# A change to a kernel

A Trainium2 kernel in raw Bass. Each change is traced through the code before it is run; then its result is given, and at the end why.

## The inputs

From the reference program:

~~~python
D_MODEL = 2048
BATCH = 1
SEQ = 256
DEPTH = 1
CHUNK = 128
A_GROUPS = 8
A_WIDTH = 1024
A_GROUP_DIM = A_WIDTH // A_GROUPS
B_HEADS = 8
B_HEAD_DIM = 128
B_WIDTH = B_HEADS * B_HEAD_DIM
Q_BLOCK = 128
N_EXPERTS = 32
TOP_K = 4
D_EXPERT = 512
SWIGLU_LIMIT = 7.0
SWIGLU_ALPHA = 1.702
DEEPNORM_ALPHA = (2.0 * DEPTH) ** 0.25
DEEPNORM_BETA = (8.0 * DEPTH) ** -0.25
LN_EPS = 1e-5
NEG_INF = -1e30
IN_SPLITS = (A_WIDTH, 2 * A_WIDTH, 2 * A_WIDTH + B_WIDTH, 2 * A_WIDTH + 2 * B_WIDTH,
             2 * A_WIDTH + 3 * B_WIDTH, 2 * A_WIDTH + 3 * B_WIDTH + B_HEADS,
             2 * A_WIDTH + 3 * B_WIDTH + B_HEADS + D_MODEL)
IN_COLS = 2 * A_WIDTH + 3 * B_WIDTH + B_HEADS + 2 * D_MODEL
kernel_name = "hybrid_sgu_fox_moe_deepnorm_adaln"
_drawn_inputs = setup_inputs
def setup_inputs(seed: int = 0) -> dict:
    key = jax.random.key(seed)
    ks = jax.random.split(key, 24)
    L, D, E, F = DEPTH, D_MODEL, N_EXPERTS, D_EXPERT
    def nrm(k, shape, scale):
        return jax.random.normal(k, shape, jnp.float32) * scale
    tril = jnp.tril(jnp.ones((CHUNK, CHUNK), jnp.float32))
    return {
        "x": nrm(ks[0], (BATCH, SEQ, D), 1.0),
        "c": nrm(ks[1], (BATCH, D), 1.0),
        "w_ada": nrm(ks[2], (L, D, 6 * D), 0.1 * D ** -0.5),
        "b_ada": nrm(ks[3], (L, 6 * D), 0.02),
        "w_in": nrm(ks[4], (L, D, IN_COLS), D ** -0.5),
        "b_f": 2.0 + nrm(ks[5], (L, B_HEADS), 0.5),
        "sgu_ln_g": 1.0 + nrm(ks[6], (L, A_GROUPS, A_GROUP_DIM), 0.02),
        "spatial_w": tril * nrm(ks[7], (L, A_GROUPS, CHUNK, CHUNK), CHUNK ** -0.5),
        "spatial_b": 1.0 + nrm(ks[8], (L, A_GROUPS, CHUNK), 0.02),
        "w_proj_a": nrm(ks[9], (L, A_WIDTH, D), A_WIDTH ** -0.5),
        "w_proj_b": nrm(ks[10], (L, B_WIDTH, D), B_WIDTH ** -0.5),
        "w_o": nrm(ks[11], (L, D, D), DEEPNORM_BETA * D ** -0.5),
        "ln1_g": 1.0 + nrm(ks[12], (L, D), 0.02),
        "ln1_b": nrm(ks[13], (L, D), 0.02),
        "router_w": nrm(ks[14], (L, D, E), D ** -0.5),
        "router_b": nrm(ks[15], (L, E), 0.01),
        "w_gate": nrm(ks[16], (L, E, D, F), D ** -0.5),
        "b_gate": nrm(ks[17], (L, E, F), 0.02),
        "w_up": nrm(ks[18], (L, E, D, F), D ** -0.5),
        "b_up": nrm(ks[19], (L, E, F), 0.02),
        "w_down": nrm(ks[20], (L, E, F, D), DEEPNORM_BETA * F ** -0.5),
        "b_down": nrm(ks[21], (L, E, D), 0.02),
        "ln2_g": 1.0 + nrm(ks[22], (L, D), 0.02),
        "ln2_b": nrm(ks[23], (L, D), 0.02),
    }
def setup_inputs(seed=0):
    import zlib
    import numpy as np
    out = dict(_drawn_inputs(seed))
    spreads = {}
    factors = {'sgu_ln_g': 5.105,
     'spatial_b': 7.315,
     'router_b': 2.717,
     'b_gate': 8.0,
     'b_up': 8.0,
     'b_down': 6.401,
     'ln2_g': 2.831,
     'ln2_b': 2.879}
    for name, (base, spread) in spreads.items():
        noise = np.random.default_rng([zlib.crc32(name.encode()), seed]).standard_normal(out[name].shape)
        drawn = base * np.exp(spread * noise) if base else spread * noise
        out[name] = __import__('jax').numpy.asarray(drawn.astype(out[name].dtype))
    for name, factor in factors.items():
        out[name] = (out[name] * factor).astype(out[name].dtype)
    return out
~~~

## The kernel

This version passes the check below. Parts that the changes do not touch are left out, as marked.

~~~python
from contextlib import ExitStack
import concourse.bass as bass
from concourse import mybir
F32 = mybir.dt.float32
F32R = mybir.dt.float32r
I32 = mybir.dt.int32
U32 = mybir.dt.uint32
ALU = mybir.AluOpType
ACT = mybir.ActivationFunctionType
AX = mybir.AxisListType
P = 128
D = 2048
SEQ = 256
TB = SEQ // P
KD = D // P
AW = 1024
HEADS = 8
E = 32
TOPK = 4
FE = 512
FC = FE // P
# ... lines 22 to 24 left out
SWI = 1.702
NEG = -1e30
SCALE = P ** -0.5
COLS = 512
SLOTS = 64
OVER = SEQ // SLOTS - 1
EXTRA = 16
TASKS = E + EXTRA
GA = 10
GG = 8
F_COL = GA * COLS
# ... lines 36 to 43 stand in the diff
U_, V_, Q_, K_, VB_ = 0, AW, 2 * AW, 3 * AW, 4 * AW
NADA1 = 2 * KD
NPROJ = D // COLS
def layer(nc, A, mod_dram, out):
    ctx = ExitStack()
    with ctx:
        def sem(name):
            return ctx.enter_context(nc.semaphore(name))
# ... lines 52 to 55 left out
        def place(name, shape, dt=F32, at=None):
            size = 4
            for n in shape[1:]:
                size *= n
            size = (size + 31) // 32 * 32
            if at is None:
                at = cursor[0]
                cursor[0] += size
            assert at + size <= room, (name, at + size, room)
            return nc.alloc_sbuf_tensor_at(name, shape, dt, offset=base + at)
        raw = [place(f"raw{s}", [P, KPU, COLS]) for s in range(RAW_SLOTS)]
        x = place("x", [P, TB, D])
        ident = place("ident", [P, P])
        ones = place("ones", [P, P])
        tri_incl = place("tri_incl", [P, P])
# ... lines 71 to 73 left out
        slot_id = place("slot_id", [P, SLOTS])
# ... lines 75 to 77 left out
        pos1 = place("pos1", [P, TB, TASKS])
# ... lines 79 to 85 left out
        task_i = place("task_i", [1, TASKS], I32)
# ... lines 87 to 110 left out
        o_hT = phase
        o_zA = o_hT + 16 * KB
        o_zG = o_zA + 40 * KB
        o_acc = o_zG + 32 * KB
        o_tmp = o_acc + 32 * KB
# ... lines 116 to 127 left out
        bg_rows = place("bg_rows", [P, P], at=o_acc + 7 * KB)
        bu_rows = place("bu_rows", [P, P], at=o_acc + 8 * KB)
        g1_row, ln1g, ln1b, sc2_row, sh2_row = [
            place(f"row_{n}", [P, D], at=o_zA + i * 8 * KB) for i, n in enumerate(["g1", "ln1g", "ln1b", "sc2", "sh2"])]
        h2 = place("h2", [P, TB, D], at=o_acc)
        h2T = place("h2T", [P, KD, SEQ], at=o_zG + 16 * KB)
        rw = place("rw", [P, KD, E], at=o_tmp)
        bdown = place("bdown", [E, D], at=o_tmp + 4 * KB)
        logit = place("logit", [P, TB, E], at=o_tmp + 2 * KB)
        mask = place("mask", [P, TB, E], at=o_tmp + 2 * KB + 256)
        onehot = place("onehot", [P, E], at=o_tmp + 2 * KB + 512)
        tops = place("tops", [P, 4], at=o_tmp + 2 * KB + 640)
        top = place("top", [P, TB, 8], at=o_tmp + 2 * KB + 768)
        topi = place("topi", [P, TB, 8], U32, at=o_tmp + 2 * KB + 832)
        topf = place("topf", [P, TB, 8], at=o_tmp + 2 * KB + 896)
# ... lines 143 to 149 stand in the diff
        flag96 = place("flag96", [N96, 1], at=o_over + 5 * KB)
        rank96 = place("rank96", [N96, 1], at=o_over + 5 * KB + 32)
# ... lines 152 to 171 stand in the diff
        x_loaded = sem("x_loaded")
        rows_loaded = sem("rows_loaded")
        landed = [sem(f"landed{s}") for s in range(EXP_SLOTS)]
# ... lines 175 to 185 left out
        loads_begun = sem("loads_begun")
# ... lines 187 to 198 left out
        main_used = sem("main_used")
# ... lines 200 to 225 left out
        cols2_done = sem("cols2_done")
# ... lines 227 to 231 left out
        mT_done = sem("mT_done")
        mT_copied = sem("mT_copied")
        row_in = {n: sem(f"in_{n}") for n in ("g1", "ln1g", "ln1b", "sc2", "sh2", "rw", "rb", "bdown", "g2", "ln2g", "ln2b")}
# ... lines 235 to 237 left out
        x1_done = sem("x1_done")
# ... lines 239 to 246 stand in the diff
        mask_done = sem("mask_done")
        pos_done = sem("pos_done")
        comb_done = sem("comb_done")
        combT_done = sem("combT_done")
        combT_copied = sem("combT_copied")
        bias_done = sem("bias_done")
        bias_copied = sem("bias_copied")
# ... lines 254 to 256 left out
        over_ranked = sem("over_ranked")
# ... lines 258 to 262 left out
        tables_done = sem("tables_done")
        hi_ready = sem("hi_ready")
        lo_ready = sem("lo_ready")
        unit_used = sem("unit_used")
# ... lines 267 to 274 stand in the diff
        gate_ready = sem("gate_ready")
        up_ready = sem("up_ready")
        gate_up = sem("gate_up")
        sig_ready = sem("sig_ready")
        act_ready = sem("act_ready")
        y_filled = sem("y_filled")
        selw_ready = sem("selw_ready")
        selwT_done = sem("selwT_done")
        selwT_filled = sem("selwT_filled")
        scattered = sem("scattered")
        scatter_added = sem("scatter_added")
# ... lines 286 to 298 left out
        def gu_unit(e, i):
            w = A["w_gate"] if i % 2 == 0 else A["w_up"]
            r = (i // 2) * KPU * P
            return w[0, e, r:r + KPU * P, :].rearrange("(k p) f -> p k f", p=P)
        def down_unit(e, c):
            return A["w_down"][0, e, c * P:(c + 1) * P, :].rearrange("p (n f) -> p n f", n=KPU)
        def flat(slot):
# ... lines 306 to 311 stand in the diff
        @block.sync
        def _(sp):
            def ada1_load(i, m):
                sp.dma_start(flat(raw[m]), ada_unit(3 * i + m // 2, m % 2)).then_inc(landed[m], 16)
# ... lines 316 to 324 left out
            def mixer_loads(g, gates, ada):
                first = isinstance(g, int) and g == 0
# ... lines 327 to 349 left out
            for n in range(NPROJ):
                for u in range(4):
                    sp.wait_ge(main_used, 4 * (GM + NPROJ + n) + u - 3)
                    sp.dma_start(raw[2 + u][:, :, :], square_unit(A["w_o"], n, u)).then_inc(landed[2 + u], 16)
            def task_load(s, src):
                sp.dma_start(raw[s][:, :, :], src).then_inc(landed[s], 16)
            sp.wait_ge(ada2_done, 4 * KD)
            for i in range(GU):
# ... lines 358 to 396 stand in the diff
                sp.dma_start(dst[:, :], src.partition_broadcast(P)).then_inc(row_in[name], 16)
            for tb in range(TB):
                sp.wait_ge(out_ready, tb + 1)
                sp.dma_start(out[0, tb * P:(tb + 1) * P, :], out_acc[:, tb, :]).then_inc(out_stored, 16)
            sp.wait_ge(out_stored, 16 * TB)
        @block.gpsimd
        def _(pool):
            steps = [0]
            def chain(ins):
                steps[0] += 1
                ins.then_inc(pool_step, 1)
                pool.wait_ge(pool_step, steps[0])
# ... lines 409 to 444 left out
            for name, dst, src in [("g1", g1_row, mod_dram[0:KD, :].rearrange("k c -> (k c)")),
# ... lines 446 to 448 left out
                pool.dma_start(dst[:, :], src.partition_broadcast(P)).then_inc(row_in[name], 16)
            pool.dma_start(rw[:, :, :], A["router_w"][0].rearrange("(k p) e -> p k e", p=P)).then_inc(row_in["rw"], 16)
            pool.dma_start(rb_row[:, :], A["router_b"][0:1, :]).then_inc(row_in["rb"], 16)
            pool.dma_start(bdown[:, :], A["b_down"][0]).then_inc(row_in["bdown"], 16)
            pool.memset(selwT[:, :], 0.0).then_inc(selwT_filled, 1)
            pool.wait_ge(tables_done, 1)
            for n in range(4):
                pool.memset(y[:, n * COLS:(n + 1) * COLS], 0.0).then_inc(y_filled, 1)
        @block.tensor
        def _(pe):
            def T(dst, src, rows=P):
                return pe.transpose(dst, src, ident[0:rows, 0:rows])
# ... lines 461 to 656 left out
            for tb in range(TB):
                last = pe.matmul(bank[0:N96, 3, 0:1], mask96[:, tb, :], ones[:, 0:1], start=(tb == 0), stop=(tb == TB - 1))
            last.then_inc(over_counted, 1)
            pe.wait_ge(comb_done, 2)
# ... lines 661 to 669 stand in the diff
            last.then_inc(over_turned, 1)
# ... lines 671 to 673 left out
            for i in range(2 * TB):
# ... lines 675 to 720 stand in the diff
                    pe.matmul(bank[:, 7 if i % 2 == 0 else 6, :], selwT[:, tb * P:(tb + 1) * P],
                              y[:, n * COLS:(n + 1) * COLS], start=True, stop=True).then_inc(scattered, 1)
            def turn_weights(q):
                pe.wait_ge(selw_ready, q + 1)
# ... lines 725 to 778 stand in the diff
                return act_.activation(dst, src, ACT.Copy, **k)
            act_.dma_start(c_rows[:, :], A["c"][0, :].rearrange("(k p) -> k p", p=P)).then_inc(c_loaded, 16)
            for dst, src in ((bada_rows[:, :], A["b_ada"][0, 0:2 * D].rearrange("(k p) -> k p", p=P)),
# ... lines 782 to 882 left out
            for n in range(NPROJ):
                for b in range(2):
                    act_.wait_ge(mT_done, 2 * n + b + 1)
                    copy(hT[:, 4 * n + 2 * b:4 * n + 2 * b + 2, :], bank[:, 4 * (n % 2) + b, :]).then_inc(mT_copied, 1)
            for tb in range(TB):
                act_.wait_ge(var1, tb + 1)
                act_.activation(rstd[:, tb:tb + 1], mv[:, tb, 1:2], ACT.Sqrt).then_inc(std1, 1)
# ... lines 890 to 965 stand in the diff
        @block.vector
        def _(dve):
            steps = [0]
            def chain(ins):
                steps[0] += 1
                ins.then_inc(dve_step, 1)
                dve.wait_ge(dve_step, steps[0])
# ... lines 973 to 1106 left out
            def norm_stats(t, tb, var):
                for i in range(4):
                    ins = dve.bn_stats(st[:, 4 * tb + i, :], t[:, tb, i * COLS:(i + 1) * COLS])
# ... lines 1110 to 1122 left out
            dve.wait_ge(cols2_done, 1)
            for tb in range(TB):
                for name in ("ln1g", "ln1b", "sc2", "sh2"):
                    dve.wait_ge(row_in[name], 16)
                chain(norm_apply(x, tb, std1, ln1g, ln1b))
# ... lines 1128 to 1136 stand in the diff
                chain(dve.max(top[:, tb, :], logit[:, tb, :]))
                chain(dve.max_index(topi[:, tb, :], top[:, tb, :], logit[:, tb, :]))
                chain(dve.tensor_copy(topf[:, tb, :], topi[:, tb, :]))
                dve.tensor_scalar(tops[:, tb:tb + 1], top[:, tb, 0:1], -1.0, None, ALU.mult).then_inc(top_done, 1)
# ... lines 1141 to 1143 left out
                for i in range(TOPK):
# ... lines 1145 to 1148 left out
                    else:
                        chain(dve.tensor_scalar(onehot[:, :], *hot, None, ALU.is_equal))
                        chain(dve.tensor_tensor(mask[:, tb, :], mask[:, tb, :], onehot[:, :], ALU.add))
                        chain(dve.scalar_tensor_tensor(out=comb[:, tb, 0:E], in0=onehot[:, :], scalar=topw[:, tb, i:i + 1],
# ... lines 1153 to 1158 stand in the diff
                ins = dve.tensor_copy(mask96[:, tb, :].rearrange("p (b e) -> p b e", b=OVER), thrice(mask[:, tb, :]))
            ins.then_inc(over_masked, 1)
            for tb in range(TB):
                ins = dve.tensor_copy(pc96[:, TB + tb, :].rearrange("p (b e) -> p b e", b=OVER), thrice(comb[:, tb, 0:E]))
            ins.then_inc(over_tabled, 1)
            dve.wait_ge(pos_done, 1)
# ... lines 1165 to 1170 stand in the diff
            dve.wait_ge(over_counted, 1)
            dve.tensor_scalar(flag96[:, :], bank[0:N96, 3, 0:1], least96[:, :], None, ALU.is_gt).then_inc(over_flagged, 1)
# ... lines 1173 to 1182 stand in the diff
            dve.tensor_copy(task_i[:, 0:E], expert_id[0:1, :])
            dve.wait_ge(over_spread, 1)
# ... lines 1185 to 1194 stand in the diff
                    for tb in range(TB):
# ... lines 1196 to 1219 stand in the diff
                dve.tensor_tensor(gate_up_T.rearrange("p (c s) -> p c s", s=SLOTS),
                                  bank[:, 6, :].rearrange("p (c s) -> p c s", s=SLOTS), bias, ALU.add).then_inc(biased, 1)
                dve.wait_ge(biased, X + 1)
                dve.tensor_scalar(g, g, LIMIT, None, ALU.min).then_inc(gate_ready, 1)
                dve.tensor_scalar(u, u, LIMIT, -LIMIT, ALU.min, ALU.max).then_inc(up_ready, 1)
                dve.wait_ge(gate_ready, X + 1)
                dve.wait_ge(up_ready, X + 1)
# ... lines 1227 to 1274 stand in the diff
                dve.wait_ge(row_in[name], 16)
            for tb in range(TB):
                o = out_acc[:, tb, :]
# ... lines 1278 to 1299 left out
~~~

## The check

Each version is built for the chip and then run in the instruction-level simulator with its race detector on. The run must end, and the outputs must be finite and agree with the reference within bounds. A version can fail by a data race, a semaphore race, a deadlock, NaN or inf, wrong values, a read of memory that it has not written, or a refusal by the build. The simulator fills memory that was never written with NaN and refuses most reads of bytes that still belong to an earlier tile.

## Change 1, to the kernel above

~~~diff
--- before.py
+++ after.py
@@ -36,8 +36,9 @@
 RAW_SLOTS = 6
 EXP_SLOTS = 8
 HI_SLOTS = 4
-LO_SLOTS = 2
+LO_SLOTS = 4
 GU = 8
+TURN = GU + FC
 KPU = 4
 PAIRS = E // 2
 KB = 1024
@@ -143,7 +144,7 @@
         topw = place("topw", [P, TB, 8], at=o_tmp + 2 * KB + 960)
         combT = place("combT", [E, SEQ], at=o_tmp + 3 * KB)
         N96 = OVER * E
-        o_over = o_acc + 8 * KB
+        o_over = o_hT + 112 * KB
         pc96 = place("pc96", [P, 2 * TB, N96], at=o_over)
         mask96 = place("mask96", [P, TB, N96], at=o_over + 2 * KB)
         pc96T = place("pc96T", [N96, 2 * SEQ], at=o_over + 3 * KB)
@@ -152,20 +153,18 @@
         place96 = place("place96", [N96, EXTRA], at=o_over + 5 * KB + 64)
         n_over = place("n_over", [1, 1], at=o_over + 5 * KB + 128)
         halves = place("halves", [1, EXTRA // 2], at=o_over + 5 * KB + 160)
-        h2hi = place("h2hi", [P, TB, D], F32R, at=o_hT)
         out_acc = place("out_acc", [P, TB, D], at=o_hT + 16 * KB)
         hi = [place(f"hi{s}", [P, KPU, COLS], F32R, at=o_hT + (32 + 8 * s) * KB) for s in range(HI_SLOTS)]
-        lo = [place(f"lo{s}", [P, KPU, COLS], F32R, at=o_hT + (64 + 8 * s) * KB) for s in range(LO_SLOTS)]
-        raw += [place(f"raw{6 + s}", [P, KPU, COLS], at=o_hT + (80 + 8 * s) * KB) for s in range(2)]
-        y = place("y", [P, D], at=o_hT + 96 * KB)
-        h2lo = place("h2lo", [P, TB, D], F32R, at=o_hT + 104 * KB)
+        lo = [place(f"lo{s}", [P, KPU, COLS], F32R, at=o_hT + o * KB) for s, o in enumerate((0, 8, 64, 72))]
+        raw += [place(f"raw{6 + s}", [P, KPU, COLS], at=o_hT + o * KB) for s, o in enumerate((104, 80))]
+        y = place("y", [P, D], at=o_hT + 112 * KB)
         hsel = place("hsel", [P, KD, P], F32R, at=o_hT + 120 * KB)
         gu_sb = place("gu_sb", [P, 2, FE], at=o_hT + 128 * KB)
         gate_up_T = gu_sb[:, 0, :]
-        act = [place(f"act{m}", [P, FC * SLOTS], at=o_hT + (132 + m) * KB) for m in range(2)]
-        sel = place("sel", [P, TB, SLOTS], F32R, at=o_hT + 134 * KB)
-        selw = place("selw", [P, TB, P], at=o_hT + 134 * KB + 512)
-        selwT = place("selwT", [P, SEQ], at=o_hT + 135 * KB + 512)
+        act = place("act", [P, FC * SLOTS], at=o_hT + 132 * KB)
+        sel = place("sel", [P, TB, SLOTS], at=o_hT + 133 * KB)
+        selw = place("selw", [P, TB, P], at=o_hT + 133 * KB + 512)
+        selwT = place("selwT", [P, SEQ], at=o_hT + 134 * KB + 512)
         g2_row, ln2g, ln2b = [place(f"row_{n}", [P, D], at=o_hT + (32 + 8 * i) * KB) for i, n in enumerate(["g2", "ln2g", "ln2b"])]
         bank = ctx.enter_context(nc.psum_tensor("bank", [P, 8, COLS], F32))
         c_loaded = sem("c_loaded")
@@ -239,8 +238,6 @@
         h2_done = sem("h2_done")
         h2T_done = sem("h2T_done")
         h2T_copied = sem("h2T_copied")
-        h2hi_done = sem("h2hi_done")
-        h2lo_done = sem("h2lo_done")
         logit_done = sem("logit_done")
         top_done = sem("top_done")
         topw_done = sem("topw_done")
@@ -267,8 +264,8 @@
         down_used = sem("down_used")
         sel_ready = sem("sel_ready")
         gathered = sem("gathered")
-        hsel_act = sem("hsel_act")
-        hsel_dve = sem("hsel_dve")
+        hsel_hi = sem("hsel_hi")
+        hsel_lo = sem("hsel_lo")
         gu_copied = sem("gu_copied")
         tsum_done = sem("tsum_done")
         biased = sem("biased")
@@ -306,6 +303,14 @@
             return slot[:, :, :].rearrange("p k f -> p (k f)")
         MAIN_FILLS = NADA1 // RAW_SLOTS
         ADA_FILLS = NADA1 // RAW_SLOTS + 1
+        PLAN = {0: (0, 4), 1: (0, 5), 2: (-1, 0), 3: (0, 6), 4: (0, 7), 5: (-1, 1),
+                6: (1, 0), 7: (1, 1), 8: (-1, 2), 9: (1, 2), 10: (1, 3), 11: (-1, 3)}
+        LAST_PLAN = {0: (0, 4), 1: (0, 5), 2: (-1, 0), 3: (0, 6), 4: (0, 7), 5: (-1, 1), 6: (-1, 2), 7: (-1, 3)}
+        TAIL_DOWN = [8, 9, 10, 11]
+        LO_BEHIND = {0: 0, 2: 1, 3: 2, 5: 3, 6: 4, 8: 5, 9: 6, 11: 7}
+        DOWN_BEHIND = {1: -3, 4: -2, 7: -1, 10: 0}
+        def place_of(plan, unit):
+            return [j for j, u in plan.items() if u == unit][0]
         EXP_FILLS = [ADA_FILLS + 2 * KD] * 2 + [MAIN_FILLS + GA + GG + 2 * NPROJ] * 4 + [0] * 2
         GM = GA + GG
         block = ctx.enter_context(nc.Block())
@@ -358,39 +363,40 @@
                 if 2 <= i < RAW_SLOTS:
                     sp.wait_ge(main_used, 4 * (GM + 2 * NPROJ) - RAW_SLOTS + i + 1)
                 if i == RAW_SLOTS:
+                    sp.wait_ge(cols2_done, 1)
+                if i == RAW_SLOTS + 1:
                     sp.wait_ge(logit_done, 1)
-                if i == RAW_SLOTS + 1:
-                    sp.wait_ge(h2lo_done, TB)
                 task_load(i, gu_unit(0, i))
-            def turn_loads(X, m, more=True):
-                if more:
-                    e = sp.value_load(task_i[0:1, bass.ds(X, 1)], min_val=0, max_val=E - 1)
-                e_down = sp.value_load(task_i[0:1, bass.ds(X - 1, 1)], min_val=0, max_val=E - 1)
-                for i in range(GU):
-                    if more:
-                        if i < 4:
-                            sp.wait_ge(lo_ready, X * GU - GU + 4 + i + 1)
-                        else:
-                            sp.wait_ge(down_used, X * FC - FC + (i - 4) + 1)
-                        if i == 0:
-                            sp.sem_inc(loads_begun, 1)
-                        task_load((4 * m + i) % EXP_SLOTS, gu_unit(e, i))
-                for c in range(FC):
-                    if more:
-                        sp.wait_ge(lo_ready, X * GU + c + 1)
-                    elif c == 0:
-                        sp.wait_ge(lo_ready, X * GU)
-                    if c == 0:
+            for i in range(GU // 2):
+                sp.wait_ge(lo_ready, i + 1)
+                task_load(i, gu_unit(1, i))
+            def expert_of(X):
+                return sp.value_load(task_i[0:1, bass.ds(X, 1)], min_val=0, max_val=E - 1)
+            def await_slot(X, j):
+                if j in DOWN_BEHIND:
+                    sp.wait_ge(down_used, X * FC + (DOWN_BEHIND[j] + 1))
+                else:
+                    sp.wait_ge(lo_ready, X * GU + LO_BEHIND[j])
+            def turn_loads(X, m, plan):
+                experts = {k: expert_of(X + k) for k in sorted({k for k, _ in plan.values()})}
+                for j, (k, i) in plan.items():
+                    await_slot(X, j)
+                    if (k == -1 and i == 0) or (k == 1 and i < 2):
                         sp.sem_inc(loads_begun, 1)
-                    task_load((4 * m + c) % EXP_SLOTS, down_unit(e_down, c))
+                    task_load((TURN * (m + 1) + j) % EXP_SLOTS, down_unit(experts[k], i) if k == -1 else gu_unit(experts[k], i))
             sp.wait_ge(tables_done, 1)
             turns = sp.value_load(turns_i[0:1, 0:1], min_val=PAIRS - 1, max_val=PAIRS - 1 + EXTRA // 2)
             with sp.Fori(0, turns) as q:
                 for m in range(2):
-                    turn_loads(q * 2 + (m + 1), m)
+                    turn_loads(q * 2 + (m + 1), m, PLAN)
             last = turns * 2 + 1
-            turn_loads(last, 0)
-            turn_loads(last + 1, 1, more=False)
+            turn_loads(last, 0, LAST_PLAN)
+            e = expert_of(last)
+            for c, j in enumerate(TAIL_DOWN):
+                await_slot(last, j)
+                if c == 0:
+                    sp.sem_inc(loads_begun, 1)
+                task_load((TURN + j) % EXP_SLOTS, down_unit(e, c))
             sp.wait_ge(unit_used, last * GU + GU)
             for name, dst, src in [("g2", g2_row, mod_dram[3 * KD:4 * KD, :].rearrange("k c -> (k c)")),
                                    ("ln2g", ln2g, A["ln2_g"][0, :]), ("ln2b", ln2b, A["ln2_b"][0, :])]:
@@ -661,9 +667,18 @@
             for tb in range(TB):
                 last = T(bank[0:E, 2, tb * P:(tb + 1) * P], comb[:, tb, 0:E])
             last.then_inc(combT_done, 1)
+            def gather(X):
+                pe.wait_ge(sel_ready, X + 1)
+                for c in range(KD):
+                    for tb in range(TB):
+                        last = pe.matmul(bank[:, 6 + c // 8, (c % 8) * SLOTS:(c % 8 + 1) * SLOTS], h2[:, tb, c * P:(c + 1) * P],
+                                         sel[:, tb, :], start=(tb == 0), stop=(tb == 1))
+                    if c % 8 == 7:
+                        last.then_inc(gathered, 1)
+            gather(0)
             pe.wait_ge(over_flagged, 1)
-            pe.matmul(bank[0:N96, 6, 0:1], tri_incl[0:N96, 0:N96], flag96[:, :], start=True, stop=True)
-            pe.matmul(bank[0:1, 6, 32:33], flag96[:, :], ones[0:N96, 0:1], start=True, stop=True).then_inc(over_ranked, 1)
+            pe.matmul(bank[0:N96, 3, 32:33], tri_incl[0:N96, 0:N96], flag96[:, :], start=True, stop=True)
+            pe.matmul(bank[0:1, 3, 64:65], flag96[:, :], ones[0:N96, 0:1], start=True, stop=True).then_inc(over_ranked, 1)
             pe.wait_ge(over_tabled, 2)
             for i in range(2 * TB):
                 last = T(bank[0:N96, 4, i * P:(i + 1) * P], pc96[:, i, :])
@@ -675,46 +690,26 @@
                 last = pe.matmul(bank[:, 5, i * EXTRA:(i + 1) * EXTRA], pc96T[:, i * P:(i + 1) * P], place96[:, :],
                                  start=True, stop=True)
             last.then_inc(over_spread, 1)
-            pe.wait_ge(combT_copied, 1)
-            pe.wait_ge(row_in["bdown"], 16)
-            for i in range(8):
-                tb, n = i // 4, i % 4
-                if i >= 2:
-                    pe.wait_ge(bias_copied, i - 1)
-                pe.matmul(bank[:, 7 if i % 2 == 0 else 0, :], combT[:, tb * P:(tb + 1) * P],
-                          bdown[:, n * COLS:(n + 1) * COLS], start=True, stop=True).then_inc(bias_done, 1)
-            def hsel_copied(b, n):
-                pe.wait_ge(hsel_act if b % 2 else hsel_dve, n * 2 + b // 2)
-            def gather(X):
-                pe.wait_ge(sel_ready, X + 1)
-                for c in range(KD):
-                    for part, src in ((0, h2hi), (1, h2lo)):
-                        o = bank[:, 2 + c // 4, (c % 4) * P + part * SLOTS:(c % 4) * P + (part + 1) * SLOTS]
-                        for tb in range(TB):
-                            last = pe.matmul(o, src[:, tb, c * P:(c + 1) * P], sel[:, tb, :], start=(tb == 0), stop=(tb == 1))
-                    if c % 4 == 3:
-                        last.then_inc(gathered, 1)
-            def gate_and_up(X):
-                for i in range(GU):
-                    if i % 2 == 0:
-                        hsel_copied(2 + i // 2, X)
-                    pe.wait_ge(lo_ready, X * GU + (i + 1))
-                    for kk in range(KPU):
-                        for part in (hi[i % HI_SLOTS], lo[i % LO_SLOTS]):
-                            last = pe.matmul(bank[:, i % 2, :], hsel[:, (i // 2) * KPU + kk, :], part[:, kk, :],
-                                             start=(i < 2 and kk == 0 and part is hi[i % HI_SLOTS]),
-                                             stop=(i >= GU - 2 and kk == KPU - 1 and part is lo[i % LO_SLOTS]))
-                    last.then_inc(unit_used, 1)
+            def gate_and_up(X, i):
+                if i == 0:
+                    pe.wait_ge(hsel_lo, X * 2 + 1)
+                if i == GU // 2:
+                    pe.wait_ge(hsel_lo, X * 2 + 2)
+                pe.wait_ge(lo_ready, X * GU + (i + 1))
+                for kk in range(KPU):
+                    for part in (hi[i % HI_SLOTS], lo[i % LO_SLOTS]):
+                        last = pe.matmul(bank[:, i % 2, :], hsel[:, (i // 2) * KPU + kk, :], part[:, kk, :],
+                                         start=(i < 2 and kk == 0 and part is hi[i % HI_SLOTS]),
+                                         stop=(i >= GU - 2 and kk == KPU - 1 and part is lo[i % LO_SLOTS]))
+                last.then_inc(unit_used, 1)
             def turn_gate_up(X):
                 pe.wait_ge(gu_copied, X * 2 + 2)
                 for c in range(2 * FC):
                     last = pe.matmul(bank[:, 6, c * SLOTS:(c + 1) * SLOTS], gu_sb[:, c // FC, (c % FC) * P:(c % FC + 1) * P],
                                      twin[:, :], start=True, stop=True)
                 last.then_inc(tsum_done, 1)
-            def scatter(X, q):
-                pe.wait_ge(y_filled, X * 4)
-                pe.wait_ge(selwT_filled, q + 1)
-                for i in range(8):
+            def scatter(q, pieces):
+                for i in pieces:
                     tb, n = i // 4, i % 4
                     if i >= 2:
                         pe.wait_ge(scatter_added, q * 8 + (i - 1))
@@ -725,54 +720,81 @@
                 for tb in range(TB):
                     last = T(bank[:, 7, tb * P:(tb + 1) * P], selw[:, tb, :])
                 last.then_inc(selwT_done, 1)
-            def down(X, q, off, parity, gather_behind=True):
-                pe.wait_ge(act_ready, X)
-                if not gather_behind:
+            def down(X, q, off, c):
+                if c == 0:
+                    pe.wait_ge(act_ready, X)
                     pe.wait_ge(y_filled, X * 4)
-                for c in range(FC):
-                    s = (off + c) % EXP_SLOTS
-                    pe.wait_ge(landed[s], (q * 3 + ((off + c) // EXP_SLOTS + EXP_FILLS[s] + 1)) * 16)
-                    for n in range(4):
-                        if c == 0 and gather_behind:
-                            hsel_copied(2 + n, X + 1)
-                        last = pe.matmul(bank[0:SLOTS, 2 + n, :], act[parity][:, c * SLOTS:(c + 1) * SLOTS],
-                                         raw[s][:, n, :], start=(c == 0), stop=(c == FC - 1))
-                    last.then_inc(down_used, 1)
-            pe.wait_ge(h2lo_done, TB)
+                s = off % EXP_SLOTS
+                pe.wait_ge(landed[s], (q * 3 + (off // EXP_SLOTS + EXP_FILLS[s] + 1)) * 16)
+                for n in range(4):
+                    last = pe.matmul(bank[0:SLOTS, 2 + n, :], act[:, c * SLOTS:(c + 1) * SLOTS],
+                                     raw[s][:, n, :], start=(c == 0), stop=(c == FC - 1))
+                last.then_inc(down_used, 1)
+            def turn(X, q, m, plan, last=False):
+                offs = [TURN * (m + 1) + place_of(plan, (-1, c)) for c in range(FC)]
+                gate_and_up(X, 0)
+                turn_gate_up(X - 1)
+                gate_and_up(X, 1)
+                gate_and_up(X, 2)
+                pe.wait_ge(hsel_lo, X * 2 + 2)
+                if m == 0:
+                    pe.wait_ge(y_filled, X * 4)
+                    pe.wait_ge(selwT_filled, q + 1)
+                    scatter(q, [0])
+                    pe.wait_ge(biased, X)
+                    scatter(q, [1])
+                else:
+                    turn_weights(q)
+                gate_and_up(X, 3)
+                if m == 0:
+                    scatter(q, [2, 3])
+                down(X, q, offs[0], 0)
+                gate_and_up(X, 4)
+                if m == 0:
+                    scatter(q, [4, 5])
+                down(X, q, offs[1], 1)
+                if m == 0:
+                    scatter(q, [6, 7])
+                gate_and_up(X, 5)
+                gate_and_up(X, 6)
+                if not last:
+                    if m == 0:
+                        pe.wait_ge(scatter_added, q * 8 + 8)
+                    else:
+                        pe.wait_ge(selwT_filled, q + 2)
+                    gather(X + 1)
+                down(X, q, offs[2], 2)
+                gate_and_up(X, 7)
+                down(X, q, offs[3], 3)
+            pe.sem_inc(down_used, FC)
             pe.wait_ge(tables_done, 1)
-            gather(0)
-            pe.sem_inc(down_used, FC)
-            pe.wait_ge(bias_copied, 8)
-            gate_and_up(0)
-            gather(1)
-            turn_gate_up(0)
+            pe.wait_ge(combT_copied, 1)
+            pe.wait_ge(row_in["bdown"], 16)
+            for i in range(GU):
+                tb, n = i // 4, i % 4
+                gate_and_up(0, i)
+                if i >= 2:
+                    pe.wait_ge(bias_copied, i - 1)
+                pe.matmul(bank[:, 4 + i % 2, :], combT[:, tb * P:(tb + 1) * P],
+                          bdown[:, n * COLS:(n + 1) * COLS], start=True, stop=True).then_inc(bias_done, 1)
+                if i == GU - 2:
+                    gather(1)
+            pe.wait_ge(bias_copied, GU)
             turns = pe.value_load(turns_i[0:1, 0:1], min_val=PAIRS - 1, max_val=PAIRS - 1 + EXTRA // 2)
             with pe.Fori(0, turns) as q:
                 for m in range(2):
-                    X = q * 2 + (m + 1)
-                    gate_and_up(X)
-                    pe.wait_ge(biased, X)
-                    if m == 0:
-                        scatter(X, q)
-                    pe.wait_ge(y_filled, X * 4)
-                    gather(X + 1)
-                    if m == 0:
-                        pe.wait_ge(scatter_added, q * 8 + 8)
-                    turn_gate_up(X)
-                    if m == 1:
-                        turn_weights(q)
-                    down(X, q, 16 + 12 * m, m)
+                    turn(q * 2 + (m + 1), q, m, PLAN)
             last_task = turns * 2 + 1
-            gate_and_up(last_task)
-            pe.wait_ge(biased, last_task)
-            scatter(last_task, turns)
+            turn(last_task, turns, 0, LAST_PLAN, last=True)
             pe.wait_ge(scatter_added, turns * 8 + 8)
             turn_gate_up(last_task)
-            down(last_task, turns, 16, 0, False)
             turn_weights(turns)
-            down(last_task + 1, turns, 20, 1, False)
+            for c in range(FC):
+                down(last_task + 1, turns, TURN + TAIL_DOWN[c], c)
+            pe.wait_ge(y_filled, last_task * 4 + 8)
+            pe.wait_ge(selwT_filled, turns + 2)
             pe.wait_ge(biased, last_task + 1)
-            scatter(last_task + 2, turns + 1)
+            scatter(turns + 1, range(8))
         @block.scalar
         def _(act_):
             def copy(dst, src, **k):
@@ -890,76 +912,82 @@
             for b in range(8):
                 act_.wait_ge(h2T_done, b + 1)
                 copy(h2T[:, 2 * b:2 * b + 2, :], bank[:, b, :]).then_inc(h2T_copied, 1)
-            act_.wait_ge(mT_done, 2 * NPROJ)
-            act_.wait_ge(main_used, 4 * (GM + 2 * NPROJ))
-            for tb in range(TB):
-                copy(h2hi[:, tb, :], h2[:, tb, :]).then_inc(h2hi_done, 1)
+            def hi_part(X, i, off, q=0):
+                s = off % EXP_SLOTS
+                act_.wait_ge(landed[s], (q * 3 + (off // EXP_SLOTS + EXP_FILLS[s] + 1)) * 16)
+                if not (isinstance(X, int) and X == 0 and i < HI_SLOTS):
+                    act_.wait_ge(unit_used, X * GU + (i + 1 - HI_SLOTS))
+                copy(hi[i % HI_SLOTS][:, :, :], raw[s][:, :, :]).then_inc(hi_ready, 1)
+            act_.wait_ge(h2_done, 2)
+            hi_part(0, 0, 0)
             for tb in range(TB):
                 act_.wait_ge(top_done, tb + 1)
                 act_.activation(topw[:, tb, 0:TOPK], top[:, tb, 0:TOPK], ACT.Exp, bias=tops[:, tb:tb + 1],
                                 accum_out=tops[:, 2 + tb:3 + tb]).then_inc(topw_done, 1)
             act_.wait_ge(combT_done, 1)
             copy(combT[:, :], bank[0:E, 2, 0:SEQ]).then_inc(combT_copied, 1)
-            def hi_part(X, q, m, i):
-                first = isinstance(X, int) and X == 0
-                off = i if first else 8 + 12 * m + i
-                s = off % EXP_SLOTS
-                act_.wait_ge(landed[s], (q * 3 + (off // EXP_SLOTS + EXP_FILLS[s] + 1)) * 16)
-                if not (first and i < HI_SLOTS):
-                    act_.wait_ge(unit_used, X * GU + (i + 1 - HI_SLOTS))
-                copy(hi[i % HI_SLOTS][:, :, :], raw[s][:, :, :]).then_inc(hi_ready, 1)
-            def hsel_odd(X):
-                for b in (3, 5):
-                    act_.wait_ge(gathered, X * 4 + (b - 1))
-                    copy(hsel[:, 4 * b - 8:4 * b - 4, :], bank[:, b, :]).then_inc(hsel_act, 1)
-            def sigmoid(X, parity):
+            def tokens_hi(X):
+                for b in range(2):
+                    act_.wait_ge(gathered, X * 2 + (b + 1))
+                    copy(hsel[:, 8 * b:8 * b + 8, 0:SLOTS], bank[:, 6 + b, :].rearrange("p (c s) -> p c s", s=SLOTS)
+                         ).then_inc(hsel_hi, 1)
+            def rows_of(X, i):
+                act_.wait_ge(unit_used, X * GU + (GU - 1 + i))
+                copy(gu_sb[:, i, :], bank[:, i, :]).then_inc(gu_copied, 1)
+            def sigmoid(X):
                 act_.wait_ge(gate_ready, X + 1)
-                act_.activation(act[parity][:, :], gate_up_T[:, 0:FC * SLOTS], ACT.Sigmoid, scale=SWI).then_inc(sig_ready, 1)
+                act_.activation(act[:, :], gate_up_T[:, 0:FC * SLOTS], ACT.Sigmoid, scale=SWI).then_inc(sig_ready, 1)
             def weights_out(q):
                 act_.wait_ge(selwT_done, q + 1)
                 copy(selwT[:, :], bank[:, 7, 0:SEQ]).then_inc(selwT_filled, 1)
-            def rows_out(X, parity):
+            def rows_down(X, half):
                 act_.wait_ge(down_used, X * FC + FC)
                 for n in range(4):
-                    copy(y[parity * SLOTS:(parity + 1) * SLOTS, n * COLS:(n + 1) * COLS],
+                    copy(y[half * SLOTS:(half + 1) * SLOTS, n * COLS:(n + 1) * COLS],
                          bank[0:SLOTS, 2 + n, :]).then_inc(y_filled, 1)
-            def turn(X, q, m, first=False, last=False):
-                parity = 1 - m
-                for i in range(HI_SLOTS, GU):
-                    hi_part(X, 0 if first else q, m, i)
-                if not first:
-                    act_.wait_ge(act_ready, X)
-                for i in range(2):
-                    act_.wait_ge(unit_used, X * GU + (GU - 1 + i))
-                    copy(gu_sb[:, i, :], bank[:, i, :]).then_inc(gu_copied, 1)
-                if last:
-                    sigmoid(X, parity)
-                    rows_out(X, m)
-                    return
-                hsel_odd(X + 1)
-                ahead = (q, 1) if m == 0 else (q + 1, 0)
-                hi_part(X + 1, *ahead, 0)
-                sigmoid(X, parity)
-                for i in range(1, HI_SLOTS):
-                    hi_part(X + 1, *ahead, i)
-                if m == 1 and not first:
+            def turn(X, q, m, plan, last=False):
+                def own(i):
+                    hi_part(X, i, TURN * (m + 1) + place_of(plan, (0, i)), q)
+                def ahead(i):
+                    if not last:
+                        hi_part(X + 1, i, TURN * (m + 1) + place_of(plan, (1, i)), q)
+                own(4)
+                sigmoid(X - 1)
+                own(5)
+                own(6)
+                if m == 1:
                     weights_out(q)
-                if not first:
-                    rows_out(X, m)
-            act_.wait_ge(h2_done, 2)
-            for i in range(HI_SLOTS):
-                hi_part(0, 0, 1, i)
-            hsel_odd(0)
-            turn(0, -1, 1, first=True)
+                own(7)
+                for i in range(3):
+                    ahead(i)
+                act_.wait_ge(act_ready, X)
+                rows_of(X, 0)
+                rows_of(X, 1)
+                if not last:
+                    tokens_hi(X + 1)
+                ahead(3)
+                rows_down(X, m)
+            for i in range(1, HI_SLOTS):
+                hi_part(0, i, i)
+            tokens_hi(0)
+            for i in range(HI_SLOTS, GU):
+                hi_part(0, i, i)
+            for i in range(3):
+                hi_part(1, i, GU + i)
+            rows_of(0, 0)
+            rows_of(0, 1)
+            tokens_hi(1)
+            hi_part(1, 3, GU + 3)
             act_.wait_ge(tables_done, 1)
             turns = act_.value_load(turns_i[0:1, 0:1], min_val=PAIRS - 1, max_val=PAIRS - 1 + EXTRA // 2)
             with act_.Fori(0, turns) as q:
                 for m in range(2):
-                    turn(q * 2 + (m + 1), q, m)
+                    turn(q * 2 + (m + 1), q, m, PLAN)
             last_task = turns * 2 + 1
-            turn(last_task, turns, 0, last=True)
+            turn(last_task, turns, 0, LAST_PLAN, last=True)
+            sigmoid(last_task)
             weights_out(turns)
-            rows_out(last_task + 1, 1)
+            rows_down(last_task + 1, 1)
             for tb in range(TB):
                 act_.wait_ge(var2, tb + 1)
                 act_.activation(rstd[:, tb:tb + 1], mv[:, tb, 1:2], ACT.Sqrt).then_inc(std2, 1)
@@ -1128,9 +1156,6 @@
                 chain(dve.scalar_tensor_tensor(out=h2[:, tb, :], in0=sc2_row[:, :], scalar=1.0, in1=x[:, tb, :],
                                                op0=ALU.add, op1=ALU.mult))
                 dve.tensor_tensor(h2[:, tb, :], h2[:, tb, :], sh2_row[:, :], ALU.add).then_inc(h2_done, 1)
-            for tb in range(TB):
-                dve.wait_ge(h2hi_done, tb + 1)
-                dve.tensor_tensor(h2lo[:, tb, :], h2[:, tb, :], h2hi[:, tb, :].bitcast(F32), ALU.subtract).then_inc(h2lo_done, 1)
             dve.wait_ge(logit_done, 1)
             chain(dve.tensor_copy(logit[:, :, :], bank[:, 0, 0:2 * E].rearrange("p (t e) -> p t e", t=TB)))
             for tb in range(TB):
@@ -1153,6 +1178,10 @@
                                                        in1=comb[:, tb, 0:E], op0=ALU.mult, op1=ALU.add))
                 dve.sem_inc(mask_done, 1)
                 dve.sem_inc(comb_done, 1)
+            def select(X):
+                for tb in range(TB):
+                    ins = dve.tensor_scalar(sel[:, tb, :], slot_id[:, :], pos1[:, tb, bass.ds(X, 1)], None, ALU.is_equal)
+                ins.then_inc(sel_ready, 1)
             def thrice(t):
                 return t.unsqueeze(1).to_broadcast([P, OVER, E])
             for tb in range(TB):
@@ -1165,6 +1194,7 @@
             chain(dve.scalar_tensor_tensor(out=pos1[:, :, 0:E], in0=bank[:, 1, 0:2 * E].rearrange("p (t e) -> p t e", t=TB),
                                            scalar=1.0, in1=mask[:, :, :], op0=ALU.add, op1=ALU.mult))
             dve.wait_ge(consts_made, NCONST)
+            select(0)
             for b in range(OVER):
                 ins = dve.tensor_scalar(pc96[:, 0:TB, b * E:(b + 1) * E], pos1[:, :, 0:E], -float((b + 1) * SLOTS), None, ALU.add)
             ins.then_inc(over_tabled, 1)
@@ -1173,10 +1203,10 @@
             dve.wait_ge(over_turned, 1)
             dve.tensor_copy(pc96T[:, :], bank[0:N96, 4, :]).then_inc(over_copied, 1)
             dve.wait_ge(over_ranked, 1)
-            chain(dve.tensor_copy(rank96[:, :], bank[0:N96, 6, 0:1]))
+            chain(dve.tensor_copy(rank96[:, :], bank[0:N96, 3, 32:33]))
             dve.tensor_scalar(place96[:, :], slot_id[0:N96, 0:EXTRA], rank96[:, :], flag96[:, :], ALU.is_equal, ALU.mult
                               ).then_inc(over_placed, 1)
-            chain(dve.tensor_copy(n_over[:, :], bank[0:1, 6, 32:33]))
+            chain(dve.tensor_copy(n_over[:, :], bank[0:1, 3, 64:65]))
             chain(dve.tensor_scalar(halves[:, :], slot_id[0:1, 0:EXTRA:2], n_over[:, :], None, ALU.is_le))
             chain(dve.tensor_reduce(turns_f[:, :], halves[:, :], AX.X, ALU.add))
             dve.tensor_scalar(turns_i[:, :], turns_f[:, :], float(PAIRS - 1), None, ALU.add)
@@ -1185,10 +1215,6 @@
             dve.tensor_copy(pos1[:, :, E:TASKS], bank[:, 5, 0:2 * EXTRA].rearrange("p (t j) -> p t j", t=TB))
             dve.tensor_copy(comb[:, :, E:TASKS], bank[:, 5, 2 * EXTRA:4 * EXTRA].rearrange("p (t j) -> p t j", t=TB))
             dve.tensor_copy(task_i[:, E:TASKS], bank[0:1, 5, 4 * EXTRA:5 * EXTRA]).then_inc(tables_done, 1)
-            def select(X):
-                for tb in range(TB):
-                    ins = dve.tensor_scalar(sel[:, tb, :], slot_id[:, :], pos1[:, tb, bass.ds(X, 1)], None, ALU.is_equal)
-                ins.then_inc(sel_ready, 1)
             def select_weighted(X, q):
                 dve.wait_ge(selwT_filled, q + 1)
                 for j in range(2):
@@ -1196,24 +1222,22 @@
                         ins = dve.tensor_scalar(selw[:, tb, j * SLOTS:(j + 1) * SLOTS], slot_id[:, :], pos1[:, tb, bass.ds(X + j, 1)],
                                                 comb[:, tb, bass.ds(X + j, 1)], ALU.is_equal, ALU.mult)
                 ins.then_inc(selw_ready, 1)
-            def lo_part(X, m, i, first=False):
-                s = i if first else (8 + 12 * m + i) % EXP_SLOTS
+            def lo_part(X, i, off):
                 dve.wait_ge(hi_ready, X * GU + (i + 1))
-                if not (first and i < LO_SLOTS):
-                    dve.wait_ge(unit_used, X * GU + (i + 1 - LO_SLOTS))
-                dve.tensor_tensor(lo[i % LO_SLOTS][:, :, :], raw[s][:, :, :], hi[i % HI_SLOTS][:, :, :].bitcast(F32),
+                dve.tensor_tensor(lo[i % LO_SLOTS][:, :, :], raw[off % EXP_SLOTS][:, :, :], hi[i % HI_SLOTS][:, :, :].bitcast(F32),
                                   ALU.subtract).then_inc(lo_ready, 1)
-            def hsel_even(X):
-                for b in (2, 4):
-                    dve.wait_ge(gathered, X * 4 + (b - 1))
-                    dve.tensor_copy(hsel[:, 4 * b - 8:4 * b - 4, :], bank[:, b, :]).then_inc(hsel_dve, 1)
-            def add_back(q):
-                for i in range(8):
+            def tokens_lo(X):
+                for b in range(2):
+                    dve.wait_ge(hsel_hi, X * 2 + (b + 1))
+                    dve.tensor_tensor(hsel[:, 8 * b:8 * b + 8, SLOTS:P], bank[:, 6 + b, :].rearrange("p (c s) -> p c s", s=SLOTS),
+                                      hsel[:, 8 * b:8 * b + 8, 0:SLOTS].bitcast(F32), ALU.subtract).then_inc(hsel_lo, 1)
+            def add_back(q, pieces=range(8)):
+                for i in pieces:
                     tb, n = i // 4, i % 4
                     dve.wait_ge(scattered, q * 8 + (i + 1))
                     o = out_acc[:, tb, n * COLS:(n + 1) * COLS]
                     dve.tensor_tensor(o, o, bank[:, 7 if i % 2 == 0 else 6, :], ALU.add).then_inc(scatter_added, 1)
-            def activate(X, e, parity):
+            def activate(X, e):
                 g, u = gate_up_T[:, 0:FC * SLOTS], gate_up_T[:, FC * SLOTS:2 * FC * SLOTS]
                 bias = bgu[:, bass.ds(e, 1), :].rearrange("p a c -> p (a c)").unsqueeze(2).to_broadcast([P, 2 * FC, SLOTS])
                 dve.wait_ge(tsum_done, X + 1)
@@ -1227,48 +1251,58 @@
                 dve.scalar_tensor_tensor(out=u, in0=u, scalar=1.0, in1=g, op0=ALU.add, op1=ALU.mult).then_inc(gate_up, 1)
                 dve.wait_ge(sig_ready, X + 1)
                 dve.wait_ge(gate_up, X + 1)
-                dve.tensor_tensor(act[parity][:, :], u, act[parity][:, :], ALU.mult).then_inc(act_ready, 1)
+                dve.tensor_tensor(act[:, :], u, act[:, :], ALU.mult).then_inc(act_ready, 1)
+            def turn(X, q, m, plan, e, last=False):
+                def own(i):
+                    lo_part(X, i, TURN * (m + 1) + place_of(plan, (0, i)))
+                own(4)
+                activate(X - 1, e)
+                own(5)
+                if not last:
+                    dve.wait_ge(gathered, X * 2 + 2)
+                    select(X + 1)
+                if m == 1:
+                    select_weighted(X - 2, q)
+                if m == 0:
+                    add_back(q, [0, 1])
+                own(6)
+                if m == 0:
+                    add_back(q, [2, 3])
+                own(7)
+                if m == 0:
+                    add_back(q, range(4, 8))
+                if not last:
+                    for i in range(3):
+                        lo_part(X + 1, i, TURN * (m + 1) + place_of(plan, (1, i)))
+                    tokens_lo(X + 1)
+                    lo_part(X + 1, 3, TURN * (m + 1) + place_of(plan, (1, 3)))
             dve.wait_ge(tables_done, 1)
-            select(0)
+            tokens_lo(0)
             for i in range(LO_SLOTS):
-                lo_part(0, 1, i, first=True)
-            for i in range(8):
+                lo_part(0, i, i)
+            select(1)
+            for i in range(GU):
+                tb, n = i // 4, i % 4
+                if i < LO_SLOTS:
+                    lo_part(0, LO_SLOTS + i, LO_SLOTS + i)
                 dve.wait_ge(bias_done, i + 1)
-                tb, n = i // 4, i % 4
-                dve.tensor_copy(out_acc[:, tb, n * COLS:(n + 1) * COLS], bank[:, 7 if i % 2 == 0 else 0, :]).then_inc(bias_copied, 1)
-            hsel_even(0)
-            dve.wait_ge(gathered, 4)
-            select(1)
-            for i in range(LO_SLOTS, GU):
-                lo_part(0, 1, i, first=True)
-            hsel_even(1)
-            activate(0, 0, 0)
-            for i in range(LO_SLOTS):
-                lo_part(1, 0, i)
+                dve.tensor_copy(out_acc[:, tb, n * COLS:(n + 1) * COLS], bank[:, 4 + i % 2, :]).then_inc(bias_copied, 1)
+            for i in range(3):
+                lo_part(1, i, GU + i)
+            tokens_lo(1)
+            lo_part(1, 3, GU + 3)
             turns = dve.value_load(turns_i[0:1, 0:1], min_val=PAIRS - 1, max_val=PAIRS - 1 + EXTRA // 2)
             with dve.Fori(0, turns) as q:
                 for m in range(2):
                     X = q * 2 + (m + 1)
-                    e = dve.value_load(task_i[0:1, bass.ds(X, 1)], min_val=0, max_val=E - 1)
-                    dve.wait_ge(gathered, X * 4 + 4)
-                    select(X + 1)
-                    if m == 1:
-                        select_weighted(X - 2, q)
-                    for i in range(LO_SLOTS, GU):
-                        lo_part(X, m, i)
-                    if m == 0:
-                        add_back(q)
-                    hsel_even(X + 1)
-                    activate(X, e, 1 - m)
-                    for i in range(LO_SLOTS):
-                        lo_part(X + 1, 1 - m, i)
+                    e = dve.value_load(task_i[0:1, bass.ds(X - 1, 1)], min_val=0, max_val=E - 1)
+                    turn(X, q, m, PLAN, e)
             last_task = turns * 2 + 1
+            e = dve.value_load(task_i[0:1, bass.ds(last_task - 1, 1)], min_val=0, max_val=E - 1)
+            turn(last_task, turns, 0, LAST_PLAN, e, last=True)
+            select_weighted(last_task - 1, turns)
             e = dve.value_load(task_i[0:1, bass.ds(last_task, 1)], min_val=0, max_val=E - 1)
-            select_weighted(last_task - 1, turns)
-            for i in range(LO_SLOTS, GU):
-                lo_part(last_task, 0, i)
-            add_back(turns)
-            activate(last_task, e, 1)
+            activate(last_task, e)
             add_back(turns + 1)
             dve.wait_ge(scatter_added, turns * 8 + 16)
             for name in ("g2", "ln2g", "ln2b"):
~~~

### Trace

1. Hunks in order.
 - LO_SLOTS goes from 2 to 4, and TURN = 12.
 - o_over moves from o_acc+8 KB to o_hT+112 KB. h2hi and h2lo go. lo sits at 0, 8, 64, 72 KB, raw[6] and raw[7] at 104 and 80, y at 112. act becomes one buffer, sel becomes F32, and selw and selwT shift.
 - Semaphores: h2hi_done and h2lo_done go; hsel_act and hsel_dve become hsel_hi and hsel_lo.
 - PLAN tables are added, and the SP loads are rewritten.
 - PE: `gather(0)` moves ahead of the overflow work and uses banks 6 and 7. The rank matmuls move to bank 3. The bias matmuls move into the task-0 gate/up loop on banks 4 and 5. The turn is rewritten.
 - ACT and DVE: `tokens_hi` and `tokens_lo` replace the hsel copies, `select(0)` moves earlier, and the turns are rewritten.

2. The address map relative to o_hT, from the printed sums: o_zA 16, o_zG 56, o_acc 88, o_tmp 120 KB.
 - h2 is [P,2,2048] F32, 16 KB, at 88..104. h2T is at 72..88.
 - rw is 120..122, the logit group 122..123, combT 123..124. bdown [32,2048] is 8 KB per partition, at 124..132.
 - hsel [P,16,128] is 8 KB, at 120..128. gu_sb is 128..132.

3. Does the new o_over collide with live data? The overflow tables end just past 117 KB, inside y's 112..120. Pool writes y after `pool.wait_ge(tables_done, 1)`. DVE increments tables_done after `dve.wait_ge(over_spread, 1)`, and over_spread is raised by the last of PE's matmuls that read pc96T and place96. The move holds.

4. raw[7] at 80..88 lies over h2T, and SP waits logit_done for i = 7, after the router matmuls. lo[3] at 72..80 is written only after tables_done, so h2T is dead there too. raw[6] at 104..112 waits cols2_done; earlier owners of that range are in left-out lines, so nothing is concluded about it.

5. Rank results in bank 3: PE writes column 32 after `pe.wait_ge(over_flagged, 1)`, which DVE raises on finishing its read of column 0. The new starts clear bits, not data, as the Trainium skill's PSUM page states, and no accumulation is open there. DVE reads columns 32 and 64 behind over_ranked. This closes.

6. Operands of the new gather: h2 and sel are both plain F32, and outputs are 64 columns at bank 6 + c//8, so c = 7 ends at column 512. DVE's `tokens_lo` takes one PSUM input and one SBUF input. Both are legal on the printed rules.

7. Who holds 120..132 when hsel is first written? Formerly PE waited `row_in["bdown"]`, issued all eight bias matmuls, and only later ran `gather(0)`. A hsel write behind gathered therefore came after the bdown DMA and after the last reads of combT and bdown. The new PE runs `gather(0)` first, and the bias matmuls come after tables_done. What now holds hsel writes back?

8. ACT's order is: combT copy, `hi_part(0, 1..3)`, then `tokens_hi(0)`. For b = 0 it waits gathered >= 1 and writes hsel chunks 0..7, columns 0..63. A chunk is 512 bytes, so chunk 6 starts at 123 KB and chunk 7 at 123.5 KB, which is combT. For b = 1 it waits gathered >= 2 and writes chunks 8..15, at 124..128 KB, the first half of bdown. Neither wait involves bias_done or row_in["bdown"].

9. First PE trip, i = 0: `gate_and_up(0, 0)` waits hsel_lo >= 1, so both halves of chunks 0..7 are written. The bias matmul then reads `combT[:, 0:128]`, bytes 123..123.5 KB, already replaced by chunk 6. That read is ordered after the overwrite, so every bias product has wrong left operands. For tb = 1 (i = 4..7), combT[:, 128:256] is chunk 7, replaced as well.

10. The same trip reads `bdown[:, 0:512]`, 124..126 KB. ACT's b = 1 copy and DVE's b = 1 subtraction write 124..128 on all partitions. PE waits for hsel_lo >= 2 only at i == GU // 2 = 4. At i = 0 and 1 it reads n = 0 and n = 1 (124..128 KB) behind lo_ready >= 1 as well, which DVE raises in `lo_part(0, 0)`, after both halves of `tokens_lo(0)`. ACT in turn has no wait on bias_done. So the hsel chunk 8..15 writes are ordered ahead of these bdown reads, which find the bytes replaced.

11. The load itself: Pool issues `pool.dma_start(bdown[:, :], ...)` with row_in["bdown"] as its completion, and the only printed wait on it is PE's, now after `gather(0)`. ACT's b = 1 copy waits on gathered, which no longer passes through that semaphore. The DMA write into 124..128 on partitions 0..31 and ACT's write are therefore unordered. The Trainium skill's DMA page says the full completion count is what shows data landed; ACT inherits no such wait.

12. The tail of the loop: at i = 6 the PE bias matmul reads bdown n = 2, 128..130 KB. ACT's `rows_of(0, 0)` waits unit_used >= 7, raised by `gate_and_up(0, 6)`, issued before that bias matmul, and writes gu_sb[:, 0] at 128..130 KB. At i = 7, n = 3 is 130..132 KB, and `rows_of(0, 1)` waits unit_used >= 8, again raised before the bias matmul. Two more unordered pairs.

13. Could task 0 stall before this? SP's loads 0..7 need cols2_done and logit_done, both raised earlier. lo_part(0, 0..3) needs hi_ready 1..4, and ACT's first four hi parts need no unit_used. hsel_lo reaches 2 from `tokens_lo(0)`. No cycle appears ahead of the overlap.

14. A middle turn, briefly. With X = 1, `down(X, q, offs[0], 0)` uses place_of(PLAN, (-1,0)) = 2, offset 14, slot 6, and SP loads (12 + 2) % 8 = 6. The units agree. `pe.sem_inc(down_used, FC)` gives 4, so `rows_down(1, 0)` waits 8, which task 0's four down units supply. No fault shows here.

15. Weighing: steps 11 and 12 are accesses to the same SBUF bytes that no wait orders. They exist on every schedule for a detector that works by ordering, and they come in task 0. The clobbered combT of step 9 would also give wrong output values, but that shows only at the final comparison, after the detector has met the bdown overlap. The forecast is a data race between the hsel writes and bdown's load or reads, with wrong values as the second candidate.

Verdict before the run: it fails with a data race (chance of passing: 3 in 100).

### Result

The version failed with a data race.

~~~text
RaceCondition: Single-core race (core 0)
WRITE(hsel_145) without proper synchronization with prior op WRITE(combT_124) which is Activation instruction #144, but this WRITE is only synchronized with Activation instructions through #143.
Prior Instruction I-3433 : ACT Activation wait:S[combT_done]>=1 out=[dt.float32@combT_124_set:[[256, 32], [1, 256]]] in=[dt.float32@bank_set+1024:[[4096, 32], [1, 256]], 0, 1, 0] func=ActivationFunctionType.Copy  update:S[combT_copied]++1
Current Instruction I-3441 : ACT Activation wait:S[gathered]>=1 out=[dt.float32r@hsel_145_set:[[2048, 128], [128, 8], [1, 64]]] in=[dt.float32@bank_set+3072:[[4096, 128], [1, 512]], 0, 1, 0] func=ActivationFunctionType.Copy  update:S[hsel_hi]++1
~~~

## Trying a fix

Step 8 found this overlap: the current write, I-3441, is `tokens_hi(0)` for b = 0, whose chunk 6 lies over the combT written by I-3433. Its wait on `gathered` covers Activation only through #143, not #144. The bdown overlaps of steps 10 to 12 need mending too.

~~~diff
--- before.py
+++ after.py
@@ -134,5 +134,5 @@
         h2T = place("h2T", [P, KD, SEQ], at=o_zG + 16 * KB)
         rw = place("rw", [P, KD, E], at=o_tmp)
-        bdown = place("bdown", [E, D], at=o_tmp + 4 * KB)
+        bdown = place("bdown", [E, D], at=o_hT + 112 * KB)
         logit = place("logit", [P, TB, E], at=o_tmp + 2 * KB)
         mask = place("mask", [P, TB, E], at=o_tmp + 2 * KB + 256)
@@ -143,5 +143,5 @@
         topf = place("topf", [P, TB, 8], at=o_tmp + 2 * KB + 896)
         topw = place("topw", [P, TB, 8], at=o_tmp + 2 * KB + 960)
-        combT = place("combT", [E, SEQ], at=o_tmp + 3 * KB)
+        combT = place("combT", [E, SEQ], at=o_hT + 135 * KB + 512)
         N96 = OVER * E
         o_over = o_hT + 112 * KB
@@ -456,7 +456,8 @@
             pool.dma_start(rw[:, :, :], A["router_w"][0].rearrange("(k p) e -> p k e", p=P)).then_inc(row_in["rw"], 16)
             pool.dma_start(rb_row[:, :], A["router_b"][0:1, :]).then_inc(row_in["rb"], 16)
-            pool.dma_start(bdown[:, :], A["b_down"][0]).then_inc(row_in["bdown"], 16)
             pool.memset(selwT[:, :], 0.0).then_inc(selwT_filled, 1)
             pool.wait_ge(tables_done, 1)
+            pool.dma_start(bdown[:, :], A["b_down"][0]).then_inc(row_in["bdown"], 16)
+            pool.wait_ge(bias_done, GU)
             for n in range(4):
                 pool.memset(y[:, n * COLS:(n + 1) * COLS], 0.0).then_inc(y_filled, 1)
~~~

combT gets 135.5 to 136.5 KB, which the old selwT held, so the end still fits. bdown borrows y's 112 to 120 KB: it lands after `tables_done`, and Pool clears y only after all eight bias products. PE needs `y_filled` only in the next turn, so no wait closes a cycle. Left-out owners of combT's new bytes and a second fault in the rewritten turns remain possible, yet a pass is more likely. Chance of passing: 74 in 100.

The patched version passed the check.

The run confirms that both moves and Pool's new order pass together; neither move was tested alone, and the patched version was not run on a chip. The patch cures the fault and keeps the early `gather(0)`. It gives up the early load of bdown, now issued after `tables_done`, and Pool clears y only after eight bias products. The forecast itself names combT's new bytes as resting on left-out owners.

## Why change 1 failed

The deciding rule comes from the message: for the checker, off TensorE, issue order on one engine does not order two writes to the same bytes; a wait that rests on the first write's completion, directly or through another engine, or an explicit drain between them, must. In the earlier passing kernel, PE waited for `combT_copied` and issued all bias matmuls before `gather(0)`, so `gathered` implied that the combT copy had completed.

A chip (not run) would be harmed: combT and hsel chunks 6 and 7 share bytes and PE reads both after both are written, so whichever ACT write lands last, one of the two operands is wrong.

The trace in hindsight. The forecast was right about a data race. Steps 7 and 8 decided it. The pair blamed was not the reported one, though the cause is shared.

Step 15 is false: "that shows only at the final comparison, after the detector has met the bdown overlap". The checker stopped on combT itself, at hsel's first write in `tokens_hi(0)`. Step 9 followed combT only to wrong products and missed that ACT's two writes are unordered.

The bdown pairs of steps 11 and 12 recount correctly, but the message does not show them. The patched version has none of them: bdown lies at 112..120 KB, its load is issued after `tables_done`, and y's memset waits for `bias_done`. Step 13's "both raised earlier" rests partly on left-out lines for `logit_done` and `cols2_done`.

To carry over. When a producer such as `gather(0)` moves ahead of waits, list every buffer overlaid by the writes that its semaphore releases, and check both that buffer's last reads and its last write, even a write on the same engine.
